# FFN entry reworked: three plain gate/up blocks instead of four, operand residues formed by accumulating DMA, and one load per group of down-projection blocks

A Trainium2 kernel in Tile, reviewed for correctness before it was run.

## The reference

~~~python
import jax, jax.numpy as jnp
from jax import lax
import numpy as np
D_MODEL = 1024
BATCH = 1
SEQ = 512
DEPTH = 2
N_MIXERS = 2
ATTN_PAIRS = ((128, 1), (512, 4), (2048, 16))
N_ATTN_GROUPS = len(ATTN_PAIRS)
HEADS_PER_GROUP = 8
HEAD_DIM = D_MODEL // HEADS_PER_GROUP
ATTN_WIDTH = HEADS_PER_GROUP * HEAD_DIM
QKV_WIDTH = N_ATTN_GROUPS * 3 * ATTN_WIDTH
N_ALIBI_HEADS = N_ATTN_GROUPS * HEADS_PER_GROUP
Q_BLOCK = 128
POOL_WINDOWS = (2, 4, 8, 16)
POOL_GROUPS = len(POOL_WINDOWS)
POOL_GROUP_DIM = D_MODEL // POOL_GROUPS
D_FF = ((8 * D_MODEL + 3 * 256 - 1) // (3 * 256)) * 256
N_ATTN_LAYERS = (DEPTH + 1) // 2
N_POOL_LAYERS = DEPTH // 2
RMS_EPS = 1e-6
kernel_name = "dilated_attn_pool_hybrid_trunk"
def rmsnorm(x, g):
    xf = x.astype(jnp.float32)
    y = xf * lax.rsqrt(jnp.mean(xf * xf, axis=-1, keepdims=True) + RMS_EPS)
    return (y * g.astype(jnp.float32)).astype(x.dtype)
def alibi_slopes():
    n = N_ALIBI_HEADS
    return jnp.exp2(-8.0 * jnp.arange(1, n + 1, dtype=jnp.float32) / n)
def dilated_window_attention(q, k, v, window, dil, slopes):
    B, S, H, D = q.shape
    L = S // dil
    w_sub = window // dil
    nb = -(-L // Q_BLOCK)
    Lp = nb * Q_BLOCK
    pad = Lp - L
    Bd = B * dil
    def fold(a):
        return a.reshape(B, L, dil, H, D).transpose(0, 2, 1, 3, 4).reshape(Bd, L, H, D)
    def band(a):
        a = jnp.pad(a, ((0, 0), (Q_BLOCK, pad), (0, 0), (0, 0))).reshape(Bd, nb + 1, Q_BLOCK, H, D)
        return jnp.concatenate([a[:, :-1], a[:, 1:]], axis=2)
    qb = jnp.pad(fold(q), ((0, 0), (0, pad), (0, 0), (0, 0))).reshape(Bd, nb, Q_BLOCK, H, D)
    kb = band(fold(k))
    vb = band(fold(v))
    s = jnp.einsum('bnqhd,bnkhd->bnhqk', qb, kb) * (D ** -0.5)
    qi = jnp.arange(Q_BLOCK)[:, None]
    ki = jnp.arange(2 * Q_BLOCK)[None, :]
    delta = Q_BLOCK + qi - ki
    blk = jnp.arange(nb)[:, None, None]
    key_idx = blk * Q_BLOCK + ki[None] - Q_BLOCK
    valid = (delta >= 0)[None] & (delta <= w_sub)[None] & (key_idx >= 0)
    bias = -slopes[:, None, None] * (delta * dil).astype(jnp.float32)[None]
    s = s + bias[None, None]
    s = jnp.where(valid[None, :, None], s, -jnp.inf)
    m = jnp.max(s, axis=-1, keepdims=True)
    p = jnp.exp(s - m)
    den = jnp.sum(p, axis=-1, keepdims=True)
    o = jnp.einsum('bnhqk,bnkhd->bnqhd', p / den, vb)
    lse = (m + jnp.log(den))[..., 0].transpose(0, 1, 3, 2)
    o = o.reshape(Bd, Lp, H, D)[:, :L]
    o = o.reshape(B, dil, L, H, D).transpose(0, 2, 1, 3, 4).reshape(B, S, H, D)
    lse = lse.reshape(Bd, Lp, H)[:, :L]
    lse = lse.reshape(B, dil, L, H).transpose(0, 2, 1, 3).reshape(B, S, H)
    return o, lse
def dilated_attention_mixer(h, w_qkv, w_out):
    B, S, _ = h.shape
    qkv = (h @ w_qkv).astype(jnp.float32).reshape(B, S, N_ATTN_GROUPS, 3, HEADS_PER_GROUP, HEAD_DIM)
    slopes = alibi_slopes().reshape(N_ATTN_GROUPS, HEADS_PER_GROUP)
    outs, lses = [], []
    for g, (window, dil) in enumerate(ATTN_PAIRS):
        o, lse = dilated_window_attention(qkv[:, :, g, 0], qkv[:, :, g, 1], qkv[:, :, g, 2], window, dil, slopes[g])
        outs.append(o)
        lses.append(lse)
    o = jnp.stack(outs, axis=0)
    wts = jax.nn.softmax(jnp.stack(lses, axis=0), axis=0)
    o = jnp.sum(wts[..., None] * o, axis=0).reshape(B, S, ATTN_WIDTH)
    return o.astype(h.dtype) @ w_out
def trailing_mean(u, w):
    B, S, C = u.shape
    c = jnp.cumsum(u, axis=1)
    shifted = jnp.concatenate([jnp.zeros((B, w, C), u.dtype), c[:, :S - w]], axis=1)
    count = jnp.minimum(jnp.arange(1, S + 1), w).astype(jnp.float32)[None, :, None]
    return (c - shifted) / count
def pooling_mixer(h, w_in, w_group, scale):
    B, S, _ = h.shape
    u = (h @ w_in).astype(jnp.float32).reshape(B, S, POOL_GROUPS, POOL_GROUP_DIM)
    ys = [trailing_mean(u[:, :, g], w) - u[:, :, g] for g, w in enumerate(POOL_WINDOWS)]
    y = jnp.stack(ys, axis=2)
    y = jnp.einsum('bsgc,gcd->bsgd', y, w_group.astype(jnp.float32)).reshape(B, S, D_MODEL)
    return (y * scale.astype(jnp.float32)).astype(h.dtype)
def swiglu_ffn(h, w_gate_up, w_down):
    gu = h @ w_gate_up
    gate, up = gu[..., :D_FF], gu[..., D_FF:]
    return (jax.nn.silu(gate) * up) @ w_down
def setup_inputs(seed: int = 0) -> dict:
    key = jax.random.key(seed)
    ks = jax.random.split(key, 13)
    f32 = jnp.float32
    nA, nP = N_ATTN_LAYERS, N_POOL_LAYERS
    return {
        "x": jax.random.normal(ks[0], (BATCH, SEQ, D_MODEL), f32),
        "attn_norm": 1.0 + 0.02 * jax.random.normal(ks[1], (nA, D_MODEL), f32),
        "w_qkv": jax.random.normal(ks[2], (nA, D_MODEL, QKV_WIDTH), f32) * D_MODEL ** -0.5,
        "w_attn_out": jax.random.normal(ks[3], (nA, ATTN_WIDTH, D_MODEL), f32) * ATTN_WIDTH ** -0.5,
        "pool_norm": 1.0 + 0.02 * jax.random.normal(ks[4], (nP, D_MODEL), f32),
        "w_pool_in": jax.random.normal(ks[5], (nP, D_MODEL, D_MODEL), f32) * D_MODEL ** -0.5,
        "w_pool_group": jax.random.normal(ks[6], (nP, POOL_GROUPS, POOL_GROUP_DIM, POOL_GROUP_DIM), f32) * POOL_GROUP_DIM ** -0.5,
        "pool_scale": 0.5 + 0.1 * jax.random.normal(ks[7], (nP, D_MODEL), f32),
        "ffn_norm": 1.0 + 0.02 * jax.random.normal(ks[8], (DEPTH, D_MODEL), f32),
        "w_ffn_gate_up": jax.random.normal(ks[9], (DEPTH, D_MODEL, 2 * D_FF), f32) * D_MODEL ** -0.5,
        "w_ffn_down": jax.random.normal(ks[10], (DEPTH, D_FF, D_MODEL), f32) * D_FF ** -0.5,
        "final_norm": 1.0 + 0.02 * jax.random.normal(ks[11], (D_MODEL,), f32),
    }
def reference(x, attn_norm, w_qkv, w_attn_out, pool_norm, w_pool_in, w_pool_group, pool_scale,
              ffn_norm, w_ffn_gate_up, w_ffn_down, final_norm):
    for i in range(DEPTH):
        j = i // N_MIXERS
        if i % N_MIXERS == 0:
            x = x + dilated_attention_mixer(rmsnorm(x, attn_norm[j]), w_qkv[j], w_attn_out[j])
        else:
            x = x + pooling_mixer(rmsnorm(x, pool_norm[j]), w_pool_in[j], w_pool_group[j], pool_scale[j])
        x = x + swiglu_ffn(rmsnorm(x, ffn_norm[i]), w_ffn_gate_up[i], w_ffn_down[i])
    return rmsnorm(x, final_norm)
_drawn_inputs = setup_inputs
def setup_inputs(seed=0):
    import zlib
    import numpy as np
    out = dict(_drawn_inputs(seed))
    spreads = {}
    factors = {'attn_norm': 4.712, 'pool_norm': 7.691, 'ffn_norm': 2.917, 'final_norm': 2.83}
    for name, (base, spread) in spreads.items():
        noise = np.random.default_rng([zlib.crc32(name.encode()), seed]).standard_normal(out[name].shape)
        drawn = base * np.exp(spread * noise) if base else spread * noise
        out[name] = __import__('jax').numpy.asarray(drawn.astype(out[name].dtype))
    for name, factor in factors.items():
        out[name] = (out[name] * factor).astype(out[name].dtype)
    return out
~~~

## The kernel before

This version passed the check below.

Parts that the change does not touch are left out, as marked.

~~~python
from collections import deque
from contextlib import ExitStack
import concourse.bass as bass
import concourse.tile as tile
from concourse import mybir
from concourse._compat import with_exitstack
F32 = mybir.dt.float32
F32R = mybir.dt.float32r
AF = mybir.ActivationFunctionType
OP = mybir.AluOpType
AX = mybir.AxisListType
PSUM = bass.MemoryType.PSUM
P = 128
S = 512
D = 1024
KC = D // P
HEADS = 8
DFF = 2816
FC = DFF // P
EPS = 1e-6
SCALE = 128 ** -0.5
NT = S // P
NI = P // NT
G = P + NI
Y16 = NT * NT
QUARTERS = ([(j, j * NI, P) for j in (3, 2, 1, 0)] + [(j, 0, j * NI) for j in (3, 2, 1)]
            + [(j, P, G) for j in (0, 3, 2, 1)])
FAR = 3.0e38
SLOPES = [2.0 ** (-8.0 * i / 24) for i in range(1, 25)]
WINDOWS = (2, 4, 8, 16)
PAD = 16
NORMS = 6
NF = 4
H2 = S // 2
K2 = KC // 2
NPLAIN = 4
WARM = 6
NSOLO = 3
PARTS = ((0, 2, False), (2, 10, True), (10, 18, True), (18, 22, False))
ENDS = 5
BACK = {"blocks": 3, "sums": 7}
BUFS = {"w": 5, "half": 2, "raw": 4, "rawhalf": 2}
COLS = {"w": D, "half": D // 2, "raw": D, "rawhalf": D // 2}
LINE = 64
APART = 28
NEAR = 11
OPEN = 2
FIXED = NEAR + OPEN
SLOTS = 15
def units_of(n):
    return (n,) if n <= KC else (n // 2, n - n // 2)
QK = [(0, 0), (0, 1), (1, 0), (1, 1), (2, 0), (2, 1)]
PIN_ORDER = (6, 7, 4, 5, 2, 3, 0, 1)
@with_exitstack
def trunk(ctx: ExitStack, tc: tile.TileContext, xT, xN, norms, w_first, w_qk, w_qkp, w_v0, w_v0p, w_v12, w_out, w_pair, w_down, w_dblock, w_pin, w_pgrp,
          consts, ident_in, invcnt_in, outT, outR):
    nc = tc.nc
    cpool = ctx.enter_context(tc.tile_pool(name="cpool", bufs=1))
    wpool = ctx.enter_context(tc.tile_pool(name="wpool", bufs=1))
    tmp = ctx.enter_context(tc.tile_pool(name="tmp", bufs=2))
    psum = ctx.enter_context(tc.tile_pool(name="psum", bufs=8, space=PSUM))
    def x_tile(k, name="x", dtype=F32):
        return cpool.tile([P, S], dtype, tag=f"x{k}", name=name)
    X = [x_tile(k) for k in range(KC)]
    nrm = cpool.tile([P, NORMS, KC], F32, name="nrm")
    ident = cpool.tile([P, P], F32, name="ident")
    ones = cpool.tile([P, 1], F32, name="ones")
    nhalf = cpool.tile([P, NT], F32, name="nhalf")
    def ps():
        return psum.tile([P, S], F32, tag="ps", name="ps")
    nc.vector.memset(ones, 1.0)
    nc.vector.memset(nhalf, -0.5)
    nc.scalar.activation(ident[:, :1], ones, AF.Copy)
    def split(hi, lo, v):
        nc.scalar.activation(hi, v, AF.Copy)
        nc.vector.tensor_tensor(lo, v, hi.bitcast(F32), op=OP.subtract)
    def split_neg(hi, lo, v):
        nc.scalar.activation(hi, v, AF.Copy, scale=-1.0)
        nc.vector.scalar_tensor_tensor(lo, v, -1.0, hi.bitcast(F32), op0=OP.mult, op1=OP.subtract)
    rings = {ring: [] for ring in BUFS}
    class Held:
        def __init__(self, ring, shift=0):
            self.live = True
            n = COLS[ring]
            if ring in ("w", "half"):
                t = wpool.tile([P, 2 * n + LINE], F32R, tag=ring, name=ring, bufs=BUFS[ring])
                self.t = [t[:, shift + i * n:shift + (i + 1) * n] for i in range(2)]
            else:
                self.t = wpool.tile([P, n], F32, tag=ring, name=ring, bufs=BUFS[ring])
            rings[ring].append(self)
        def done(self):
            self.live = False
    def free(ring, n=1):
        old = rings[ring]
        return all(not t.live for t in (old[len(old) - BUFS[ring] + i] for i in range(n) if len(old) + i >= BUFS[ring]))
    class Plain:
        def __init__(self, *srcs, shift=0, lean=False):
            self.srcs, self.n, self.w, self.shift, self.lean = srcs, sum(src.shape[-1] for src in srcs), None, shift, lean
            loads.append((self, {"raw": 1}, self.load))
            steps.append((self, "w", self.split))
        def load(self):
            self.raw = Held("raw")
            o = 0
            for src in self.srcs:
                nc.sync.dma_start(self.raw.t[:, o:o + src.shape[-1]], src)
                o += src.shape[-1]
        def split(self):
            self.w = Held("w", self.shift)
            hi, lo = (t[:, :self.n] for t in self.w.t)
            if self.lean:
                nc.scalar.activation(hi, self.raw.t[:, :self.n], AF.Copy)
                nc.scalar.activation(lo, hi.bitcast(F32), AF.Copy, scale=-1.0)
                o = 0
                for src in self.srcs:
                    nc.gpsimd.dma_start(lo[:, o:o + src.shape[-1]], src.bitcast(F32R), accum_op=OP.add)
                    o += src.shape[-1]
            else:
                split(hi, lo, self.raw.t[:, :self.n])
            self.raw.done()
    class Pair:
        def __init__(self, src, shift, back):
            self.src, self.shift, self.back, self.w = src, shift, back, {}
            self.n = src.shape[-1] // 4
            loads.append((self, {"raw": 2, "rawhalf": 1}, self.load))
        def steps(self):
            return [(self, "w", self.blocks), (self, "w", self.sums), (self, "w", self.more), (self, "half", self.last)]
        def load(self):
            n = self.n
            self.a, self.b, self.c = (Held(r).t[:, :c * n] for r, c in (("raw", 2), ("raw", 2), ("rawhalf", 1)))
            self.held = rings["raw"][-2], rings["raw"][-1], rings["rawhalf"][-1]
            nc.sync.dma_start(self.b, self.src[:, :2 * n])
            nc.sync.dma_start(self.a, self.src[:, n:3 * n])
            nc.sync.dma_start(self.c, self.src[:, :n])
            nc.gpsimd.dma_start(self.b.rearrange("p (a c) -> p a c", a=2),
                                self.src[:, None, 3 * n:].to_broadcast([P, 2, n]), accum_op=OP.add)
        def take(self, name, ring, raw):
            self.w[name] = w = Held(ring, self.shift)
            w.n = self.n
            split(*(t[:, :raw.shape[-1]] for t in w.t), raw)
        def blocks(self):
            self.take("b", "w", self.a)
        def sums(self):
            self.take("s", "w", self.b)
# ... lines 144 to 155 left out
    def pump(n=1, must=False):
        turn[0] += not must
        for i in range(n):
# ... lines 159 to 167 left out
            steps.popleft()[2]()
    def pairs(*srcs, shift=LINE // 4, back=False):
        these = [Pair(src, shift, back) for src in srcs]
        for parts in zip(*(p.steps() for p in these)):
            steps.extend(parts)
        units.append((these,))
    def share(n, *srcs, shift=0, lean=False):
        unit = Plain(*srcs, shift=shift, lean=lean)
        each = unit.n // n
        units.extend([(unit, i * each, each, i == n - 1) for i in range(n)])
    def plain_gu(layer, j):
        src = w_pair[layer, j]
        share(1, src[:, S:3 * S], lean=True)
        share(1, src[:, 3 * S:], src[:, :S], lean=True)
    def plain(*srcs, lean=False):
        for src in srcs:
            share(1, src, lean=lean)
    for h in range(HEADS):
        if h == 0:
            plain(*[w_qk[u] for u in range(len(QK) - NF)])
        for g in range(3):
            if h == 1 and g < NSOLO:
                plain(*[w_qk[len(QK) - NF + 2 * g + c] for c in range(2)])
            elif h:
                pairs(w_qkp[3 * h - 3 - NSOLO + g])
        if h == 0:
            plain(w_v0[0], w_v0[1])
        elif h % 2 == 0:
            pairs(w_v0p[h // 2 - 1])
        else:
            pairs(w_v12[h // 2, 0], w_v12[h // 2, 1], shift=APART)
    plain(*[w_out[m] for m in range(KC)])
    def ffn_plan(layer):
        j = 0
        for i, (first, end, block) in enumerate(PARTS):
            while j < min(max(end + block, NPLAIN), FC):
                if j < NPLAIN:
                    plain_gu(layer, j)
                else:
                    pairs(w_pair[layer, j], shift=0, back=True)
                j += 1
            if block:
                for m in range(K2):
                    pairs(w_dblock[sum(p[2] for p in PARTS) * layer + sum(p[2] for p in PARTS[:i]), m],
                          shift=0, back=True)
            else:
                sizes = units_of(end - first)
                step = D // (sizes[0] * P) if len(sizes) == 1 else 1
                for m in range(0, KC, step):
                    o = first * P
                    for n in sizes:
                        share(step, *[w_down[layer, q, :, o:o + n * P] for q in range(m, m + step)], lean=True,
                              shift=LINE // 4 * (layer == 1 and end == FC and m + step > KC - ENDS))
                        o += n * P
    ffn_plan(0)
    plain(*[w_pin[m] for m in PIN_ORDER], lean=True)
    ffn_plan(1)
    class Share:
        def __init__(self, held, o, n, last):
            self.t, self.whole, self.last = [t[:, o:o + n] for t in held.t], held, last
        def done(self):
            if self.last:
                self.whole.done()
    def weights():
        unit, *share = units.popleft()
        while unit.w is None:
            pump(must=True)
        return Share(unit.w, *share)
    class Product:
        def __init__(self, n, ins, w=None, keep=None):
            self.n, self.ins, self.done, self.p, self.w = n, ins, 0, ps(), w
            self.sizes = units_of(n)
            self.tiles, self.keep = keep or [], keep is not None
        def where(self, k):
            i = 0
            while k >= self.sizes[i]:
                k -= self.sizes[i]
                i += 1
            if i == len(self.tiles):
                self.tiles.append(weights())
            return self.tiles[i], k
        def add(self, ks, cols=slice(0, S), pos=None):
            for k in ks:
                if self.w:
                    w, c = self.w, k if pos is None else pos + k
                else:
                    held, c = self.where(k)
                    w = held.t
                    if c == self.sizes[len(self.tiles) - 1] - 1 and not self.keep:
                        held.done()
                s = slice(c * P, (c + 1) * P)
# ... lines 259 to 267 left out
    def slot(name, dtype=F32R, apart=False, open=False, far=False):
# ... lines 269 to 279 left out
        if i in loose:
            taken[i] = None
            t = cpool.tile([P, 2 * S + LINE], dtype, tag=f"slot{i}", name=name, bufs=1)
# ... lines 283 to 287 left out
    room["near"] = cpool.tile([P, NEAR * 2 * S + LINE], F32R, name="near")
# ... lines 289 to 297 left out
    def square(layer, k, engine=None):
        sq = tmp.tile([P, S], F32, name="sq", bufs=3)
# ... lines 300 to 302 left out
        acc[layer] = sq
    def scaled(layer, k, hi, lo, on_dve=False):
        g = nrm[:, layer, k:k + 1]
        if on_dve:
            nc.vector.tensor_scalar(hi, X[k], g, None, op0=OP.mult)
        else:
            nc.scalar.activation(hi, X[k], AF.Copy, scale=g)
        nc.vector.scalar_tensor_tensor(lo, X[k], g, hi.bitcast(F32), op0=OP.mult, op1=OP.subtract)
        operand[layer, k] = hi, lo
    def note(layer, k):
        if layer < 4:
# ... lines 314 to 316 left out
    def rstd(parts):
        nt = parts[0].shape[1] // P
        pc = ps()
        for i, a in enumerate(parts):
            for t in range(nt):
                for c in range(0, P, NI):
                    nc.tensor.matmul(pc[c:c + NI, t:t + 1], a[:, t * P + c:t * P + c + NI], ones,
                                     start=i == t == 0, stop=i == len(parts) - 1 and t == nt - 1)
        v = tmp.tile([P, nt], F32, tag="var", name="var")
        nc.vector.tensor_scalar(v, pc[:, :nt], 1.0 / D, EPS, op0=OP.mult, op1=OP.add)
        r, n = tmp.tile([P, nt], F32, tag="rcol", name="rcol"), nt // 2
        for t in range(0, nt, n):
            nc.gpsimd.tensor_tensor(r[:, t:t + n], v[:, t:t + n], nhalf[:, :n], op=OP.pow)
        return [r[:, t:t + 1] for t in range(nt)]
    def spread(r):
# ... lines 332 to 336 left out
    def row_of(pr):
        row = tmp.tile([P, S], F32, name="row", bufs=1)
        nc.scalar.activation(row, pr, AF.Copy)
        return row
    def begin(n, layer, ks):
# ... lines 342 to 409 left out
    def chained(T, one, two, scratch, n, inner=False, after={}):
# ... lines 411 to 447 left out
        if not inner:
            nc.scalar.activation(two[:, left], alpha, AF.Copy, scale=-1.0)
        behind(6)
        return alpha
# ... lines 452 to 457 left out
    def normed(layer, k, row, h, t, chained=False):
        for i in range(2):
            c = k + i * K2
            nc.vector.scalar_tensor_tensor(h.t[:, i * S:(i + 1) * S], X[c], nrm[:, layer, c:c + 1], row,
                                           op0=OP.mult, op1=OP.mult)
        hq = h.t.rearrange("p (a b c) -> p a b c", a=2, b=2)
        tq = t.t.rearrange("p (a b c) -> p a b c", a=2, b=2)
        nc.vector.tensor_sub(tq[:, :, 0], hq[:, :, 1], hq[:, 0])
        nc.vector.tensor_sub(t.t[:, H2:S], t.t[:, :H2], h.t[:, 3 * H2:])
        if chained:
            nc.vector.scalar_tensor_tensor(t.t[:, 3 * H2:], t.t[:, H2:S], -1.0, h.t[:, S:3 * H2], op0=OP.mult, op1=OP.subtract)
        else:
            nc.vector.tensor_add(t.t[:, 3 * H2:], t.t[:, H2:S], h.t[:, S:3 * H2])
        return h, t
    def halves_of(hi, lo):
        return [tuple(v[:, a * H2:(a + 1) * H2] for v in (hi, lo)) for a in range(2)]
    def in_a_row(t):
        return t.rearrange("p (y x z) -> p x y z", y=Y16, z=2)
    with tc.tile_pool(name="opool", bufs=1) as opool:
        early = opool.tile([P, HEADS, S], F32R, tag="o", name="early")
        with tc.tile_pool(name="apool", bufs=1) as apool:
            const = apool.tile([P, 5 * P], F32, name="const")
            d0, d12, swap = const[:, :2 * G], (const[:, 2 * G:2 * G + P], const[:, 2 * G + P:3 * G]), const[:, 3 * G:3 * G + P]
            rows = {}
            QKV = {}
            A = {}
            def scaled_by(t, p, blocks):
                nc.vector.tensor_mul(by_block(t) if blocks else t, p, rows["row"])
            def evac(h, u, p):
                g, c = QK[u]
                t = apool.tile([P, S], F32, name=f"qk{g}{c}")
                scaled_by(t, p, g == 0)
                QKV[h, g, c] = t
            def values12(after={}):
                t = apool.tile([P, NT, 4 * P], F32, name="v12")
# ... lines 493 to 545 left out
            VT = []
            def turn_values(h):
                t = apool.tile([P, NT, 2 * P], F32, name="v0")
# ... lines 549 to 556 left out
            def scores0(h):
                q0, k0 = QKV[h, 0, 0], QKV[h, 0, 1]
                b0 = apool.tile([P, 2 * G], F32, name="b0")
                nc.gpsimd.tensor_scalar(b0, d0, -SLOPES[h], None, op0=OP.mult)
                b12 = apool.tile([P, G], F32, name="b12")
                for g, b in ((1, b12[:, :P]), (2, b12[:, P:])):
                    nc.gpsimd.tensor_scalar(b, d12[g - 1], -SLOPES[8 * g + h], None, op0=OP.mult)
                st = apool.tile([P, 2, 2, 2, NT], F32, name="st")
                nm = apool.tile([P, 2, NT], F32, name="nm")
                s0 = apool.tile([P, NT, G], F32, name="s0")
                for blocks, bias in (((1, 2, 3), b0[:, :G]), ((0,), b0[:, G:])):
# ... lines 568 to 576 left out
                    nc.vector.scalar_tensor_tensor(
                        s0[:, blocks[0]:blocks[0] + n], p[:, :n * G].rearrange("p (a k) -> p a k", a=n), SCALE,
                        bias[:, None].to_broadcast([P, n, G]), op0=OP.mult, op1=OP.add)
                nc.vector.tensor_reduce(st[:, 0, 0, 0, :], s0, axis=AX.X, op=OP.max)
                nc.vector.tensor_scalar(nm[:, 0, :], st[:, 0, 0, 0, :], -1.0, None, op0=OP.mult)
                for b in range(NT):
                    nc.scalar.activation(s0[:, b], s0[:, b], AF.Exp, bias=nm[:, 0, b:b + 1],
                                         accum_out=st[:, 0, 0, 1, b:b + 1])
                A[h] = dict(b12=b12, st=st, nm=nm, s0=s0)
            def scores12(h):
                b12, st, nm = A[h]["b12"], A[h]["st"], A[h]["nm"]
                s12 = apool.tile([P, NT, G], F32, name="s12")
# ... lines 589 to 596 left out
                for b, p, k in ((b12[:, :P], p, slice(0, P)), (b12[:, P:], n[:, :P], slice(P, G))):
                    nc.vector.scalar_tensor_tensor(
                        s12[:, :, k], p.rearrange("p (r k) -> p r k", r=NT), SCALE,
                        b[:, None, :].to_broadcast([P, NT, b.shape[1]]), op0=OP.mult, op1=OP.add)
                nc.vector.tensor_reduce(st[:, 0, 1, 0, :], s12, axis=AX.X, op=OP.max)
                nc.vector.tensor_scalar(nm[:, 1, :], st[:, 0, 1, 0, :], -1.0, None, op0=OP.mult)
                for r in range(NT):
                    v = s12[:, r]
                    nc.scalar.activation(v, v, AF.Exp, bias=nm[:, 1, r:r + 1], accum_out=st[:, 0, 1, 1, r:r + 1])
                A[h]["s12"] = s12
            def scatter(h):
                far = apool.tile([P, 2, 2 * NT, NT], F32, tag="b12", name="far")
# ... lines 609 to 611 left out
            def merge(h):
                st, s0, s12, far = (A[h][name] for name in ("st", "s0", "s12", "far"))
                mx = apool.tile([P, 2, NT], F32, name="mx")
                ex = apool.tile([P, 2, 2, NT], F32, name="ex")
                dd = apool.tile([P, 2, 2, NT], F32, name="dd")
                co = apool.tile([P, 2, NT], F32, name="co")
                p = ps()
                nc.tensor.matmul(p[:, :64], swap, far.rearrange("p s r -> p (s r)"), start=True, stop=True)
                nc.vector.tensor_mul(far.rearrange("p (q r) b -> p q r b", r=NT),
                                     p[:, :64].rearrange("p (q b r) -> p q r b", b=NT, r=NT),
                                     place[:, None, None].to_broadcast([P, 4, NT, NT]))
                nc.vector.tensor_reduce(st[:, 1].rearrange("p a s r -> p (a s r)"), far, axis=AX.X, op=OP.add)
                nc.vector.tensor_max(mx, st[:, 0, :, 0, :], st[:, 1, :, 0, :])
                nc.vector.tensor_sub(ex, st[:, :, :, 0, :], mx[:, None].to_broadcast([P, 2, 2, NT]))
# ... lines 626 to 630 left out
                for b in (1, 2, 3, 0):
                    nc.vector.tensor_scalar(s0[:, b], s0[:, b], co[:, 0, b:b + 1], None, op0=OP.mult)
                for r in range(NT):
                    v = s12[:, r]
                    nc.scalar.activation(v, v, AF.Copy, scale=co[:, 1, r:r + 1])
            T0 = []
            def turn0(h):
                s0 = A[h]["s0"]
                if not T0:
                    T0.append(apool.tile([P, 2 * NT - 1, P], F32, name="t0"))
# ... lines 641 to 654 left out
            def turn12(h):
                s12 = A[h]["s12"]
                if not T12:
                    T12.append(apool.tile([P, 2, NT, P], F32, name="t12"))
# ... lines 659 to 686 left out
            late = [apool.tile([P, S], F32R, tag=tag, name="early") for tag in ("t0", "o0")]
            late12 = apool.tile([P, 2, S], F32R, tag="t12", name="early")
            latev = apool.tile([P, 4, S], F32R, tag="v12", name="early")
            U = ([(early[:, 2 * k], early[:, 2 * k + 1]) for k in range(K2)]
                 + [(latev[:, 2 * k], latev[:, 2 * k + 1]) for k in range(2)]
                 + [(late12[:, 0], late12[:, 1]), tuple(late)])
            H, T, o = {}, {}, []
            def prepare(k):
                h, t = normed(0, k, rows["row"], Held("raw"), Held("raw"))
                for i in range(2):
                    held["h", k + i * K2], b = slot("h")
                    H[k + i * K2] = b[:, 0], b[:, 1]
                    split(*H[k + i * K2], h.t[:, i * S:(i + 1) * S])
                T["11", k] = halves_of(*H[k])[0]
                T["21", k], T["22", k] = halves_of(*H[k + K2])
                for i, names in enumerate((("1", "2"), ("3", "4"))):
# ... lines 703 to 705 left out
                    else:
                        c = k - 2 + 2 * i
                        b = x_tile(c, "tx", F32R), x_tile(c + K2, "tx", F32R)
                    split(*b, t.t[:, i * S:(i + 1) * S])
                    for name, v in zip(names, halves_of(*b)):
                        T[name, k] = v
# ... lines 712 to 714 left out
            def halve(h):
                if h < 3:
                    OP2[h] = tuple(apool.tile([P, S], F32R, tag=f"qk{h}{c}", name="oh") for c in range(2))
                else:
                    held["o", h], b = slot("oh", open=h == 3)
                    OP2[h] = b[:, 0], b[:, 1]
                split(*OP2[h], o[h])
            def scratch(name):
                return apool.tile([P, S], F32, tag="scratch", name=name, bufs=3)
            nc.sync.dma_start(nrm, norms)
            lead = [Product(KC, stream(0), w=(None, None)) for i in range(NF)]
            idle = apool.tile([P, H2], F32, tag="s0", name="idle")
# ... lines 727 to 730 left out
            for k in range(KC):
                if k % 2 == 0:
                    rawh, wh = Held("raw"), Held("w")
                    rawh.done()
                    wh.done()
                    raw, (hi, lo) = rawh.t, wh.t
                s = slice(k % 2 * NF * P, (k % 2 + 1) * NF * P)
                nc.sync.dma_start(X[k], xT[:, k, :])
                nc.sync.dma_start(raw[:, s], w_first[k])
                if k:
                    scaled(0, k, *U[k])
                    nc.scalar.activation(hi[:, s], raw[:, s], AF.Copy)
                else:
                    nc.scalar.activation(hi[:, s], raw[:, s], AF.Copy)
                    scaled(0, k, *U[k], on_dve=True)
                nc.vector.tensor_tensor(lo[:, s], raw[:, s], hi[:, s].bitcast(F32), op=OP.subtract)
                for j, (w, v) in enumerate(((hi, 0), (hi, 1), (lo, 0))):
                    for i, f in enumerate(lead):
                        c = (k % 2 * NF + i) * P
# ... lines 750 to 752 left out
            square(0, KC - 1)
            nc.sync.dma_start(ident, ident_in)
            nc.sync.dma_start(const[:, :3 * G + P], consts[:, :3 * G + P])
            rcol = rstd([acc[0]])
            lead += begin(1, 0, range(3))
            rows["row"] = apool.tile([P, S], F32, tag="row", name="row")
            nc.scalar.activation(rows["row"], spread(rcol), AF.Copy)
            lead[-1].add(range(3, KC))
            def later(f, *a):
                return lambda: f(*a)
            def between(h, g):
# ... lines 764 to 768 left out
                return {} if h % 2 else {2: [later(output, h - 1)]}
            prepare(0)
            for u in range(NF):
                evac(0, u, lead[u].p)
            lead += begin(1, 0, range(KC))
            prepare(1)
            for u in range(NF, len(QK)):
                evac(0, u, lead[u].p)
            place = apool.tile([P, NT], F32, name="place")
            nc.sync.dma_start(place, consts[:, 3 * G + P:])
            VT[:] = [scratch("vt") for c in range(2)]
            for c in range(2):
# ... lines 781 to 783 left out
                scaled_by(VT[c], p, True)
                prepare(2 + c)
            scores12(0)
            turn_values(0)
            scatter(0)
            for h in range(1, HEADS):
                for g in range(3):
# ... lines 791 to 796 left out
                    else:
                        for c in range(2):
                            QKV[h, g, c] = apool.tile([P, S], F32, name=f"qk{g}{c}")
                        seven(T, QKV[h, g, 0], QKV[h, g, 1], scratch, between(h, g), g == 0)
                if h == 1:
                    whole = opool.tile([P, HEADS, S], F32, tag="o", name="o")
                    o.extend(whole[:, h, :] for h in range(HEADS))
                if h == HEADS - 1:
                    X[:] = [x_tile(k) for k in range(KC)]
                    for k in range(KC):
                        nc.gpsimd.dma_start(X[k], xN[:, k, :])
                if h % 2 == 0:
                    VT[:] = [apool.tile([P, S], F32, tag=tag, name="vt") for tag in ("row", "o0")]
# ... lines 810 to 835 left out
                if lead:
                    f = lead.pop(0).add([last])
                else:
                    f = Product(HEADS, heads).add(range(HEADS))
                if m == KC - 1:
                    for key in [key for key in held if key[0] == "o"]:
                        give(key)
                x = X[m].rearrange("p (q c r) -> p q c r", c=NT, r=NT)
                nc.vector.tensor_add(x, x, f.p.rearrange("p (r c q) -> p q c r", r=NT, c=NT))
                note(1, m)
    with tc.tile_pool(name="fpool", bufs=2) as fpool:
        room["far"] = fpool.tile([P, SLOTS * 2 * S + LINE // 2], F32R, tag="far", name="far", bufs=1)
        def ftile(name, n=S):
            return fpool.tile([P, PAD + S], F32, tag="f", name=name, bufs=6)[:, :n]
        act = {}
        def keep(j, up):
            held["a", j], t = slot("a")
            act[j] = t[:, 0], t[:, 1]
            split(*act[j], up)
        def ffn(layer, nxt, lead, row):
            op = nxt - 1
            def gu():
                return lead.pop(0).p if lead else product(op)
            def plain_pair(j, up):
                pg = gu()
                gt = ftile("gt")
                nc.vector.tensor_mul(gt, pg, row)
                prepare(j)
                pu = gu()
                if j == NPLAIN - 1:
                    for k in range(KC):
                        give((op, k))
                nc.vector.tensor_mul(up, pu, row)
                nc.scalar.activation(gt, gt, AF.Silu)
                nc.vector.tensor_mul(up, up, gt)
            T = {}
            def prepare(k):
                h, t = normed(op, k, row, Temp(), Temp(), True)
                hq, b22 = h.t.rearrange("p (a b c) -> p a b c", a=2, b=2), h.t[:, 3 * H2:]
                held["t", k, 0], b = slot("tb", apart=True)
                split(b[:, 0].rearrange("p (a c) -> p a c", a=2), b[:, 1].rearrange("p (a c) -> p a c", a=2), hq[:, :, 0])
                T["11", k], T["21", k] = (tuple(b[:, e, i * H2:(i + 1) * H2] for e in range(2)) for i in range(2))
                for i, names in enumerate((("1", "2"), ("3", "4"))):
                    held["t", k, 1 + i], b = slot("tt", apart=True)
                    split(b[:, 0], b[:, 1], t.t[:, i * S:(i + 1) * S])
                    for a, name in enumerate(names):
                        T[name, k] = tuple(b[:, e, a * H2:(a + 1) * H2] for e in range(2))
                if k % 2 == 0:
                    held["t", k, 3], T["n"] = slot("tn", apart=True)
                n = tuple(T["n"][:, e, k % 2 * H2:(k % 2 + 1) * H2] for e in range(2))
                split_neg(*n, b22)
                T["22", k] = n
                h.done()
                t.done()
            B, U, late = {}, {}, deque()
            def place(name, i):
                held["d", name, i], b = slot("d" + name, apart=True)
                return halves_of(b[:, 0], b[:, 1])
            def operands(i, u):
                B["11", i], B["21", i] = place("b", i)
                B["1", i], B["2", i] = place("12", i)
                t = tmp.tile([P, S], F32, tag="row", name="t", bufs=1)
                split(*B["11", i], u[:, :H2])
                nc.vector.tensor_sub(t[:, :H2], u[:, H2:], u[:, :H2])
                split(*B["1", i], t[:, :H2])
                U["u"], U["t"] = u, t
            def operands_right(i, v):
                u, t = U["u"], U["t"]
                nc.vector.tensor_sub(t[:, H2:], t[:, :H2], v[:, H2:])
                split(*B["2", i], t[:, H2:])
                if i % 2 == 0:
                    U["n"] = place("n", i)
# ... lines 908 to 910 left out
                nc.vector.tensor_sub(u[:, :H2], v[:, H2:], u[:, H2:])
                split(*B["3", i], u[:, :H2])
            def operands_left(i, v):
                u, t = U["u"], U["t"]
                split(*B["21", i], v[:, :H2])
                nc.vector.scalar_tensor_tensor(u[:, H2:], t[:, H2:], -1.0, v[:, :H2], op0=OP.mult, op1=OP.subtract)
                split(*B["4", i], u[:, H2:])
            def later(f, *a):
                return lambda: f(*a)
# ... lines 920 to 925 left out
            def strassen_pair(u, first=None, right=None):
# ... lines 927 to 938 left out
                if not right:
                    nc.scalar.activation(gt, gt, AF.Silu)
                    nc.vector.tensor_mul(u[:, H2:], u[:, H2:], gt[:, H2:])
                nc.vector.scalar_tensor_tensor(u[:, :H2], left, -1.0, gt[:, :H2], op0=OP.mult, op1=OP.mult)
            def gate_up(j, ahead):
                first, block = next((p[0], p[2]) for p in PARTS if p[0] <= j < p[1])
                u = tmp.tile([P, S], F32, tag="sq", name="u", bufs=3) if block or ahead else ftile("up")
                i, odd = (j - first) // 2, j % 2
                if j < NPLAIN:
                    plain_pair(j, u)
                elif block and odd and j == FC - 1:
# ... lines 950 to 970 left out
            for first, end, block in PARTS:
                while j < min(max(end + block, NPLAIN), FC):
                    gate_up(j, block and j == end)
                    j += 1
# ... lines 975 to 978 left out
                if block:
                    D = dict(B)
# ... lines 981 to 1006 left out
        invcnt = fpool.tile([P, PAD], F32, name="invcnt", bufs=1)
        nc.gpsimd.dma_start(invcnt, invcnt_in)
        wg = {}
        for i in (1, 0):
            raw = Held("raw")
            nc.sync.dma_start(raw.t, w_pgrp[i])
            for half in range(2):
                held["wg", i, half], t = slot("wg", far=True)
                wg[i, half] = t[:, 0], t[:, 1]
                split(*wg[i, half], raw.t[:, half * S:(half + 1) * S])
            raw.done()
        lead = begin(2, 2, range(KC - 2))
        row = finish(lead, 2, range(KC - 2, KC))
        Y = {}
        def pool(g):
            Y[g] = []
            for c in range(2):
                left = KC - 2 * len(Y) - c + 2
                lead.extend(begin(min(left, 3) - len(lead), 2, range(KC)))
                p = lead.pop(0).p
                u = ftile("u", PAD + S)
# ... lines 1028 to 1036 left out
                else:
                    cur = ftile("s", PAD + S)
                    nc.vector.tensor_tensor_scan(cur[:, PAD:], u[:, PAD:], u[:, PAD - w:PAD - w + S], 0.0,
                                                 op0=OP.add, op1=OP.subtract)
                mean = tmp.tile([P, PAD], F32, name="mean")
                nc.vector.tensor_mul(mean[:, :w], cur[:, PAD:PAD + w], invcnt[:, :w])
                y = u[:, PAD:]
                nc.vector.scalar_tensor_tensor(y[:, w:], cur[:, PAD + w:], 1.0 / w, y[:, w:],
                                               op0=OP.mult, op1=OP.subtract)
                nc.vector.tensor_sub(y[:, :w], mean[:, :w], y[:, :w])
                held["y", g, c], t = slot("y", far=True)
                Y[g].append((t[:, 0], t[:, 1]))
                split(*Y[g][-1], y)
        def mix(g):
            for c in range(2):
                f = Product(2, lambda k: Y[g][k], w=wg[g // 2, g % 2]).add(range(2), pos=2 * c)
                m = 2 * g + c
                nc.vector.scalar_tensor_tensor(X[m], f.p, nrm[:, 5, m:m + 1], X[m],
                                               op0=OP.mult, op1=OP.add)
                held[3, m], t = slot("n")
                scaled(3, m, t[:, 0], t[:, 1])
                square(3, m, nc.gpsimd)
            for c in range(2):
                give(("y", g, c))
# ... lines 1061 to 1090 left out
        def emit(half, r):
            pr = spread(r)
            def out(ks):
                for k in ks:
                    y = X[k][:, halves[half]]
                    nc.vector.scalar_tensor_tensor(y, y, nrm[:, 4, k:k + 1], pr[:, :H2], op0=OP.mult, op1=OP.mult)
                    nc.sync.dma_start(outT[k], y)
            return out
        scaled_last, turned = {}, {}
        ends_room = fpool.tile([P, 4, 2, S], F32, tag="far", name="ends", bufs=1)
        def scale_last(k, on_dve=False):
# ... lines 1102 to 1104 left out
            if on_dve:
                nc.vector.tensor_scalar(y, x, g, None, op0=OP.mult)
            else:
                nc.scalar.activation(y, x, AF.Copy, scale=g)
            scaled_last[k] = y
        def turn_last(ks):
# ... lines 1111 to 1148 left out
        for t in range(H2 // P):
            y = ends_room[:, 2 + t]
            for half in range(2):
                if half:
                    nc.scalar.activation(y[:, half], turned[half, t], AF.Copy, scale=r[t])
                else:
                    nc.vector.tensor_scalar(y[:, half], turned[half, t], r[t], None, op0=OP.mult)
                (nc.scalar if t and half else nc.sync).dma_start(outR[t * P:(t + 1) * P, half * S:(half + 1) * S], y[:, half])
def kernel(**inputs):
    import numpy as np
# ... lines 1159 to 1161 left out
    def tiled(w):
        k, m = w.shape[-2] // P, w.shape[-1] // P
        lead = w.shape[:-2]
        w = w.reshape(*lead, k, P, m, P)
        n = len(lead)
        return w.transpose(*range(n), n + 2, n + 1, n, n + 3).reshape(*lead, m, P, k * P)
    q = v["w_qkv"][0].reshape(KC, P, 9, HEADS, P).transpose(3, 2, 1, 0, 4)
# ... lines 1169 to 1197 left out
    arrays = {
# ... lines 1199 to 1213 left out
        "consts": np.concatenate([main, first, np.where(d4 >= 0, 4.0 * d4, FAR),
                                  np.tile(np.where(d4 >= 0, 4.0 * d4, FAR)[:NI, :NI], (NT, 1)),
# ... lines 1216 to 1223 left out
    aps = {n: nc.dram_tensor(n, a.shape, F32, kind="ExternalInput").ap() for n, a in arrays.items()}
    out = nc.dram_tensor("out", (2, D * H2), F32, kind="ExternalOutput").ap()
# ... lines 1226 to 1232 left out
~~~

## The change

The FFN now runs only three gate/up column blocks as plain products before switching to the seven-product form, which saves PE work. The half-matrix operands for that form must therefore be ready sooner, so `prepare(2)` and `prepare(3)` are packed around blocks 1 and 2. To keep the Vector engine from becoming the bottleneck, their low parts are formed as `-hi` on the Scalar engine plus an accumulating DMA of the original value. The narrow `w_down` blocks of one unit are now fetched by a single three-dimensional DMA instead of one DMA per block.

~~~diff
--- before.py
+++ after.py
@@ -32,9 +32,9 @@
 NORMS = 6
 NF = 4
 H2 = S // 2
 K2 = KC // 2
-NPLAIN = 4
+NPLAIN = 3
 WARM = 6
 NSOLO = 3
 PARTS = ((0, 2, False), (2, 10, True), (10, 18, True), (18, 22, False))
 ENDS = 5
@@ -73,8 +73,12 @@
     nc.scalar.activation(ident[:, :1], ones, AF.Copy)
     def split(hi, lo, v):
         nc.scalar.activation(hi, v, AF.Copy)
         nc.vector.tensor_tensor(lo, v, hi.bitcast(F32), op=OP.subtract)
+    def moved(hi, lo, v):
+        nc.scalar.activation(hi, v, AF.Copy)
+        nc.scalar.activation(lo, hi.bitcast(F32), AF.Copy, scale=-1.0)
+        nc.gpsimd.dma_start(lo, v.bitcast(F32R), accum_op=OP.add)
     def split_neg(hi, lo, v):
         nc.scalar.activation(hi, v, AF.Copy, scale=-1.0)
         nc.vector.scalar_tensor_tensor(lo, v, -1.0, hi.bitcast(F32), op0=OP.mult, op1=OP.subtract)
     rings = {ring: [] for ring in BUFS}
@@ -94,27 +98,30 @@
         old = rings[ring]
         return all(not t.live for t in (old[len(old) - BUFS[ring] + i] for i in range(n) if len(old) + i >= BUFS[ring]))
     class Plain:
         def __init__(self, *srcs, shift=0, lean=False):
-            self.srcs, self.n, self.w, self.shift, self.lean = srcs, sum(src.shape[-1] for src in srcs), None, shift, lean
+            self.srcs, self.n, self.w, self.shift, self.lean = srcs, sum(src.shape[-1] * (src.shape[1] if len(src.shape) == 3 else 1) for src in srcs), None, shift, lean
             loads.append((self, {"raw": 1}, self.load))
             steps.append((self, "w", self.split))
+        def views(self, t):
+            o = 0
+            for src in self.srcs:
+                q = src.shape[1] if len(src.shape) == 3 else 1
+                v = t[:, o:o + q * src.shape[-1]]
+                yield v.rearrange("p (q c) -> p q c", q=q) if len(src.shape) == 3 else v, src
+                o += q * src.shape[-1]
         def load(self):
             self.raw = Held("raw")
-            o = 0
-            for src in self.srcs:
-                nc.sync.dma_start(self.raw.t[:, o:o + src.shape[-1]], src)
-                o += src.shape[-1]
+            for v, src in self.views(self.raw.t):
+                nc.sync.dma_start(v, src)
         def split(self):
             self.w = Held("w", self.shift)
             hi, lo = (t[:, :self.n] for t in self.w.t)
             if self.lean:
                 nc.scalar.activation(hi, self.raw.t[:, :self.n], AF.Copy)
                 nc.scalar.activation(lo, hi.bitcast(F32), AF.Copy, scale=-1.0)
-                o = 0
-                for src in self.srcs:
-                    nc.gpsimd.dma_start(lo[:, o:o + src.shape[-1]], src.bitcast(F32R), accum_op=OP.add)
-                    o += src.shape[-1]
+                for v, src in self.views(lo):
+                    nc.gpsimd.dma_start(v, src.bitcast(F32R), accum_op=OP.add)
             else:
                 split(hi, lo, self.raw.t[:, :self.n])
             self.raw.done()
     class Pair:
@@ -215,9 +222,9 @@
                 step = D // (sizes[0] * P) if len(sizes) == 1 else 1
                 for m in range(0, KC, step):
                     o = first * P
                     for n in sizes:
-                        share(step, *[w_down[layer, q, :, o:o + n * P] for q in range(m, m + step)], lean=True,
+                        share(step, w_down[layer, m:m + step, :, o:o + n * P].rearrange("q p c -> p q c"), lean=True,
                               shift=LINE // 4 * (layer == 1 and end == FC and m + step > KC - ENDS))
                         o += n * P
     ffn_plan(0)
     plain(*[w_pin[m] for m in PIN_ORDER], lean=True)
@@ -859,26 +866,29 @@
             def plain_pair(j, up):
                 pg = gu()
                 gt = ftile("gt")
                 nc.vector.tensor_mul(gt, pg, row)
-                prepare(j)
+                prepare((0, 1, 3)[j])
                 pu = gu()
                 if j == NPLAIN - 1:
                     for k in range(KC):
                         give((op, k))
                 nc.vector.tensor_mul(up, pu, row)
                 nc.scalar.activation(gt, gt, AF.Silu)
                 nc.vector.tensor_mul(up, up, gt)
+                if j == 1:
+                    prepare(2)
             T = {}
             def prepare(k):
+                parted = moved if k else split
                 h, t = normed(op, k, row, Temp(), Temp(), True)
                 hq, b22 = h.t.rearrange("p (a b c) -> p a b c", a=2, b=2), h.t[:, 3 * H2:]
                 held["t", k, 0], b = slot("tb", apart=True)
-                split(b[:, 0].rearrange("p (a c) -> p a c", a=2), b[:, 1].rearrange("p (a c) -> p a c", a=2), hq[:, :, 0])
+                parted(b[:, 0].rearrange("p (a c) -> p a c", a=2), b[:, 1].rearrange("p (a c) -> p a c", a=2), hq[:, :, 0])
                 T["11", k], T["21", k] = (tuple(b[:, e, i * H2:(i + 1) * H2] for e in range(2)) for i in range(2))
                 for i, names in enumerate((("1", "2"), ("3", "4"))):
                     held["t", k, 1 + i], b = slot("tt", apart=True)
-                    split(b[:, 0], b[:, 1], t.t[:, i * S:(i + 1) * S])
+                    parted(b[:, 0], b[:, 1], t.t[:, i * S:(i + 1) * S])
                     for a, name in enumerate(names):
                         T[name, k] = tuple(b[:, e, a * H2:(a + 1) * H2] for e in range(2))
                 if k % 2 == 0:
                     held["t", k, 3], T["n"] = slot("tn", apart=True)
~~~

## The check

The check is the build for the chip, then a run in the instruction-level simulator with its race detector on. The run must end, and the outputs must be finite and agree with the reference within bounds. The ways it can end:

A. it passes
B. a data race: two accesses to the same memory (SBUF, PSUM or DRAM) that nothing orders, a PSUM bank conflict among them
C. a semaphore race: a wait that different increments can meet, or an increment or clear that is not ordered with a wait and can change what the wait sees
D. deadlock or hang: instructions wait on each other for ever, whether the build finds the cycle, the simulator stops, or the run times out
E. NaN or inf turns up in an output or on the way
F. wrong values: finite, but they differ from the reference by more than the check allows
G. a read of memory that was never written or still holds another tile's data, or an access out of bounds
H. the build refuses the kernel: no space, an operand or instruction that the hardware rules do not allow, or a check of the builder such as low-precision accumulation
I. the chip stops the program with an error

## The review, before the run

**Schedule against plan.** `ffn_plan` and the `ffn` loop share the bound `min(max(end + block, NPLAIN), FC)`. With `NPLAIN = 3`, both give blocks 0–2, then the down product of part 0, then 3–10, 11–18 and 19–21. Weight units are therefore consumed in the order they are queued. `w_pair[layer, j]` is one array for every j, so block 3 can be read as a pair without a new layout in the code shown.

**Even block plain, odd block seven-product.** Block 2 leaves its `u` (tag "sq", three buffers) to be combined with block 3, and the part 0 down product now falls between them. The same separation already exists at blocks 10 and 11, where block 10 runs ahead and the down block product precedes 11. The dispatch inside `gate_up` is not fully shown, so this is the least certain place. A parity assumption there would most likely fail at build.

**`prepare` order.** Block 0 calls `prepare(0)`. Block 1 calls `prepare(1)` and then `prepare(2)`. Block 2 calls `prepare(3)`. The order stays 0, 1, 2, 3, so `T["n"]` is allocated at even k and its second half is filled at the following odd k. All four precede block 3, the first user of T. `(0, 1, 3)[j]` is indexed only for j = 0..2.

**Lifetimes.** `give((op, k))` moves to block 2, after its `pu`, which is the last plain product. `row` is last read there too. `operands` puts its `t` under tag "row" with one buffer, and no plain block follows block 2, so that reuse is no tighter than before.

**Slots.** There are 13 + 15 = 28.
- Before `give` in block 2: 8 operand slots, 14 T slots and 2 activation slots make 24, plus any temporaries.
- The old block 3 reached the same 24, plus any down operands of block 2.
- The end-of-block peak of 14 T and 14 D slots is unchanged.

Shifted and unshifted slots were already live at once. The placement code is hidden, but pressure does not rise.

**`moved`.** ACT writes `hi`, ACT writes `lo = -hi`, and then GpSimd's queue accumulates `v` into `lo`. Tile sees the DMA as a write after ACT's write of `lo`, and PE's reads follow the DMA. The DMA's read of `h.t` or `t.t` is an accessor of that temporary, so reuse of its space waits for it. `h.done()` changes only bookkeeping in Python. The skill's DMA page requires accumulates to come from GpSimd and each destination element to be named once; both hold.

**Shapes and dtypes.** `hq[:, :, 0]` and the rearranged `lo` are both [128, 2, 256]. The other two transfers are [128, 512]. Runs are 1 KiB or more, and partitions come from dim 0. `v.bitcast(F32R)` keeps source and destination dtypes equal, the form the lean `Plain.split` already uses. The new element is an SBUF source, and no rule forbids it.

**`views`.** For part 0, step = 1024/256 = 4, so the source is [128, 4, 256] and `n` = 1024. For part 3, step is 2 and the source is [128, 2, 512], again 1024. `"p (q c) -> p q c"` gives the old concatenation order, and `share` takes 256 or 512 columns per block as before. Two-dimensional sources keep the old path.

**Queue order and deadlock.** Each added dependency points from a later instruction to an earlier one. GpSimd gains transfers but no wait on future work. Successive `prepare` calls may be delayed by DMA completion, which costs time only.

**PSUM.** The pool and product code are unchanged. Six plain products remain, which should still cover the started-ahead products, since the weight ring has five buffers.

**Numerics.** `-hi + v` is the same residue as `v - hi`. One more block out of 22 goes through the seven-product form, which 18 already used.

Chances: A 0.74, B 0.03, C 0.01, D 0.07, E 0.01, F 0.04, G 0.03, H 0.06, I 0.01.
Forecast: A.

## The result

The version passed the check. It also gave the right result on a Trainium2 chip.

## Which parts matter

Each of these was run through the same check:

- the change without its part at lines 36 to 36 (from `NPLAIN = 4`) of the kernel before: was refused by the build ("IndexError: tuple index out of range /   line 1016, in trunk: ffn(0, 2, lead, row) /   line 983, in ffn: gate_up(j, block and j == end)")
- the change without its part at lines 113 to 116 (from `o = 0`) of the kernel before: was refused by the build ("AssertionError: in_.size() = 131072, out.size() = 32768 in_.shape = (128, 4, 256), out.shape = (128, 256) /   line 354, in finish: f.add(ks) /   line 274, in add: pump(2)")

## Why

**Block count and `prepare` index.** `NPLAIN = 3` and `prepare((0, 1, 3)[j])` belong together. `ffn_plan` and the loop in `ffn` share the bound `min(max(end + block, NPLAIN), FC)`, so both run blocks 0–2, then part 0's down product, then 3–10, 11–18 and 19–21. The plan queues weights in the order the loop takes them. With `NPLAIN` left at 4 the build stopped with "IndexError: tuple index out of range" under `gate_up`. That agrees with a fourth plain block, j = 3, indexing a tuple of three.

**Order of the four `prepare` calls.** Block 0 calls `prepare(0)`, block 1 calls `prepare(1)` and then `prepare(2)`, and block 2 calls `prepare(3)`. `T["n"]` is taken anew only under `if k % 2 == 0`, and an odd k fills its second half. In the order 0, 1, 3, 2, the call for k = 3 would overwrite the half that belongs to k = 1, and `T["22", 1]` would hold wrong numbers (not run). All four come before block 3, the first seven-product block of this loop.

**The accumulating DMA in `moved`.** ACT writes `hi`, then ACT writes `lo` as minus `hi`, then `nc.gpsimd.dma_start(lo, v.bitcast(F32R), accum_op=OP.add)` adds `v`. The DMA reads and rewrites the bytes ACT wrote, so Tile orders it after ACT and orders TensorE's later reads after it. The Trainium skill's page "DMA: Bandwidth & Descriptors" allows accumulation only from GpSimd. It also says a float32r source is read as float32, so a float32r destination counts as a cast, which is likewise GpSimd only. Issued from `nc.sync`, this transfer would break both rules (not run).

**The DMA's source.** `v` is a view of `h.t` or `t.t`. `h.done()` and `t.done()` run in Python while the transfer may still be waiting. The DMA is nevertheless a recorded read of that memory, so a later writer waits for it. The `split` form ended its read with a Vector instruction; the new form ends it with a DMA, which may delay the reuse.

**The three-dimensional load.** For part 0 the source is `w_down[layer, m:m + step, :, o:o + n * P].rearrange("q p c -> p q c")` with step 4, which is [128, 4, 256]. `views` gives the destination the same shape, and `"p (q c) -> p q c"` lays the four blocks side by side as before, so `share` still cuts 256 columns each. With the old loop in `split` (lines 113 to 116, the accumulating transfer into `lo`), the build refused the kernel with "in_.shape = (128, 4, 256), out.shape = (128, 256)", because `src.shape[-1]` counts only the last dimension. The same loop in `load` was rewritten too; leaving that one out was not run.

**Lifetimes and slots.** `give((op, k))` follows the last `pu`, now in block 2. Just before it there are 8 operand slots, at most 14 for T (three per k plus two "tn") and at most two activations, against 28 in all.

**Not settled.** No run leaves out `moved` alone, or `prepare(2)` at the end of block 1 alone, so no run shows either to be needed, though nothing else in the lines shown prepares k = 2. The dispatch for an even plain block followed by an odd seven-product block lies in lines left out, as do the `Temp` class and the slot placement. Only the pass as a whole speaks for them. Whether the change saves time is not shown.

## On a chip

The version also gave the right result on a Trainium2 chip, so the simulator's pass was borne out there for the inputs used. The hazard to look for with this form is an accumulate that overlaps another access to the same bytes: the Trainium skill's page "DMA: Bandwidth & Descriptors" reports lost writes in that case on trn2. Here the order rests on the dependencies taken from the code of `moved`, and nothing shown gives the run time.

## The review in hindsight

The forecast was right. The steps that decided it were the trip count of the shared bound, the remark that `(0, 1, 3)[j]` "is indexed only for j = 0..2", and the shape [128, 4, 256] worked out for part 0. Both refused builds agree with these: four plain blocks overrun the tuple, and the error text prints that very shape.

One reason was inexact. The review says "`v.bitcast(F32R)` keeps source and destination dtypes equal". The DMA page says a float32r source is read as float32, so a float32r destination always casts. The transfer is legal because GpSimd issues it, and GpSimd may both cast and accumulate. The conclusion stands, but the stated reason would have misled for a queue other than GpSimd's.

The review gave its least trust to the dispatch in `gate_up`, whose lines are partly left out. That was a fair place to name, and it held.

## What to carry to other kernels

When a loop bound changes together with a table indexed by the loop variable, check that the table covers every trip; here the old bound with the new table was refused by the build. When several slices become one source with an extra dimension, find every place that sizes a transfer by its last dimension alone: the old loop in `split` gave 256 columns for a source of four times 256. When a vector subtraction becomes an accumulating DMA, check that GpSimd issues it, that it is ordered after the write it adds to, and that the source is not rewritten before it has been read.
